# A change to a kernel

A Trainium2 kernel in raw Bass. Each change is traced through the code before it is run; then its result is given, and at the end why.

## The inputs

From the reference program:

~~~python
D_MODEL = 2048
BATCH = 1
SEQ = 256
DEPTH = 1
MIX_WIDTH = D_MODEL
DIFF_WIDTH = MIX_WIDTH // 2
MLA_WIDTH = MIX_WIDTH - DIFF_WIDTH
DH_DIFF = 64
DV_DIFF = 2 * DH_DIFF
H_DIFF = DIFF_WIDTH // DV_DIFF
QK_NOPE = 128
QK_ROPE = 64
QK_HEAD = QK_NOPE + QK_ROPE
V_MLA = 128
H_MLA = MLA_WIDTH // V_MLA
Q_LORA = 512
KV_LORA = 256
ROPE_THETA = 10000.0
D_FF = ((8 * D_MODEL + 3 * 256 - 1) // (3 * 256)) * 256
REL_BUCKETS = 32
REL_MAX_DIST = 128
Q_BLOCK = 128
EPS = 1e-6
Q_DIFF_COLS = H_DIFF * 2 * DH_DIFF
K_DIFF_COLS = H_DIFF * 2 * DH_DIFF
V_DIFF_COLS = H_DIFF * DV_DIFF
IN_COLS = Q_DIFF_COLS + K_DIFF_COLS + V_DIFF_COLS + Q_LORA + KV_LORA + QK_ROPE
CONV_WIDTH = D_MODEL // 2
CONV_K = 3
HEAD_DIM = 128
ATTN_WIDTH = D_MODEL // 2
N_HEADS = ATTN_WIDTH // HEAD_DIM
D_FF_2 = 4 * D_MODEL
BLOCK_Q = 128
SPLIT_SIZES = (CONV_WIDTH, CONV_WIDTH, CONV_WIDTH,
               ATTN_WIDTH, ATTN_WIDTH, ATTN_WIDTH,
               N_HEADS, D_MODEL, D_MODEL)
def setup_inputs(seed=0):
    out = dict(first_inputs(seed))
    for name, value in second_inputs(seed + 1).items():
        if name != "x":
            out[name + "_2"] = value
    return out
def setup_inputs(seed=0):
    import zlib
    import numpy as np
    out = dict(_drawn_inputs(seed))
    spreads = {}
    factors = {'g_norm1': 8.0,
     'g_q_diff': 8.0,
     'g_k_diff': 8.0,
     'lambda_vecs': 8.0,
     'g_subln': 8.0,
     'g_q_a': 8.0,
     'g_kv_a': 8.0,
     'g_q_mla': 8.0,
     'g_k_mla': 8.0,
     'g_norm2': 6.931,
     'g_mix_2': 3.077,
     'b_gate_2': 8.0,
     'g_mlp_2': 15.387,
     'g_final_2': 7.314,
     'b_f_2': 4.275}
    for name, (base, spread) in spreads.items():
        noise = np.random.default_rng([zlib.crc32(name.encode()), seed]).standard_normal(out[name].shape)
        drawn = base * np.exp(spread * noise) if base else spread * noise
        out[name] = __import__('jax').numpy.asarray(drawn.astype(out[name].dtype))
    for name, factor in factors.items():
        out[name] = (out[name] * factor).astype(out[name].dtype)
    return out
~~~

## The kernel

This version passes the check below. Parts that the changes do not touch are left out, as marked.

~~~python
import concourse.bass as bass
from concourse import mybir
from contextlib import ExitStack, contextmanager
import math
import numpy as np
F32 = mybir.dt.float32
F32R = mybir.dt.float32r
ACT = mybir.ActivationFunctionType
ALU = mybir.AluOpType
AX = mybir.AxisListType
P = 128
S = 256
TT = S // P
D = 2048
DC = D // P
NW = 512
UC = 2
DU = 2
# ... lines 19 to 46 left out
NROW1 = sum(k for _, k in ROWS1.values())
NROW2 = sum(k for _, k in ROWS2.values())
# ... lines 49 to 52 left out
NPRO = 32
PRO_RING = 4
GAPS = [0] * 12 + [2 * ((i + 1) * 24 // 39 - i * 24 // 39) for i in range(38)] + [0] * 3 + [2]
LAST_OUT = 2 * len(GAPS) - 1
ORDER = "".join("w" + "a" * g for g in GAPS)
assert len(GAPS) == 54 and sum(GAPS) == 80 - NPRO
# ... lines 59 to 67 left out
WIDE = len(LOAD_OF)
GT2 = PARTS.index("gt2")
assert WIDE == 80 and sum(n for _, _, n in PROLOGUE) == NPRO
S_TURNS = 5
S_STEPS = 4
# ... lines 73 to 95 stand in the diff
    if a < WIDE:
        return [LOAD_OF[a][0]] if last_of_group(a) else []
    return [len(GROUPS) + (a - WIDE) // 4] if a % 4 == 3 else []
def sums_by(a):
    if a < NPRO:
# ... lines 101 to 119 left out
def modulation(u):
    def products(v):
        after = [0, 1] if v == 0 else [v // DU + 1]
        if v == LAST_OUT:
            after = [len(GAPS) - 1]
        elif v % DU or after == [len(GAPS) - 1]:
            after = []
        return [NPRO + LOADS_A.index(k) for j in after if v >= 0 and j < len(LOADS_W) - 1
# ... lines 128 to 133 stand in the diff
    events += [("columns", n) for a in early(u - 1) for n in completed(a)]
    return events + [("part", a) for a in early(u) + products(u)]
def takes_bank(what, n_):
    return what != "part" or (NPRO <= n_ < WIDE and n_ % 2 == 0) or (LEAD <= n_ < NPRO and LOAD_OF[n_][1] == 0)
def banks_of(u):
    return sum(2 if what == "row" else 1 for what, n_ in modulation(u) if takes_bank(what, n_))
def pieces_of(n_):
    kind, k0, n = GROUPS[n_]
    return list(range(k0 // UC, (k0 + n) // UC)) if kind == 1 else []
# ... lines 143 to 145 left out
class Ledger:
# ... lines 147 to 150 left out
    def next(self, kind):
        self.n[kind] = self.n.get(kind, 0) + 1
        return self.value(kind, self.n[kind])
    def value(self, kind, n, times=1):
        if self.i is None or not self.per.get(kind, 0):
            return n
        return n + self.i * (times * self.per[kind])
    def landed(self, ld):
        return self.value("load", 16 * (ld // RAW + 1), 16 // RAW)
    @contextmanager
    def turns(self, i, count, per):
        before = dict(self.n)
        self.i, self.per = i, {"load": per.get("split", 0) // DU, **per}
# ... lines 164 to 169 left out
def build(nc, A, out, scr_bias, scr_x):
    ctx = ExitStack()
    with ctx:
        def sb(name, shape, dt=F32, c=ctx):
            return c.enter_context(nc.sbuf_tensor(name, shape, dt))
        def sem(name):
            return ctx.enter_context(nc.semaphore(name))
        sb("to_line", [P, 96])
        raw = sb("raw", [P, RAW, DU * UC * NW])
        w_hi = sb("w_hi", [P, SPL, UC * NW], F32R)
        w_lo = sb("w_lo", [P, SPL, UC * NW], F32R)
        with ExitStack() as c1:
            xT = sb("xT", [P, DC, S], F32, c1)
            early_mix = sb("early_mix", [P, 2, DU * UC * NW], F32, c1)
        mixT_hi = sb("mixT_hi", [P, DC, S], F32R)
        mixT_lo = sb("mixT_lo", [P, DC, S], F32R)
        with ExitStack() as c1:
            actT_hi = sb("actT_hi", [P, DC, S], F32R, c1)
            actT_lo = sb("actT_lo", [P, DC, S], F32R, c1)
# ... lines 189 to 194 left out
        sb("stretch", [P, 2 * DC * S])
# ... lines 196 to 199 left out
        wide = sb("wide", [P, TT, D])
        work = sb("work", [P, 2, TT * NW])
        stg, sq = work[:, 0, :], work[:, 1, :]
# ... lines 203 to 265 left out
        def mixes1(half_, m, n=1):
# ... lines 267 to 269 left out
        acc = [ctx.enter_context(nc.psum_tensor(f"acc{i}", [P, TT, NW], F32)) for i in range(3)]
        bank = [ctx.enter_context(nc.psum_tensor(f"bank{i}", [P, NW], F32)) for i in range(2)]
# ... lines 272 to 278 left out
        unit_used = sem("unit_used")
# ... lines 280 to 284 left out
        bank_hi = sem("bank_hi")
        tmp_ready = sem("tmp_ready")
        tmp_used = sem("tmp_used")
        stg_ready = sem("stg_ready")
# ... lines 289 to 301 left out
        dch = sem("dch")
# ... lines 303 to 351 left out
        y_ready = sem("y_ready")
        y_scaled = sem("y_scaled")
        y_out = sem("y_out")
        mixed_ready = sem("mixed_ready")
        sums_ready = sem("sums_ready")
# ... lines 357 to 362 stand in the diff
                    -1: [("qkN", 2), ("v", 4)], 0: [("qkT", 2)], 7: [("qk", 1)], 9: [("qkN", 1)], 11: [("qkT", 1)],
                    15: [("qk", 3)], 17: [("qkN", 3)], 19: [("qkT", 3)], 23: [("v", 5)]}.get(v, [])
            w = v - 24
            if w == 7:
                todo.append(("lat0",))
# ... lines 368 to 396 left out
        UNITS = len(SLOTS)
# ... lines 398 to 400 left out
        def _(pe):
            L = Ledger()
            def wait_bank():
# ... lines 404 to 406 left out
                if before:
                    pe.wait_ge(bank_free[b], before if L.i is None else before + L.i * (L.per["bank"] // 2))
# ... lines 409 to 411 left out
            def unit(p, act, k0, first, last, width=NW, todo=()):
                u = L.n.get("unit", 0)
                if first:
# ... lines 415 to 419 left out
                for c in range(UC):
                    for t in range(TT):
                        for s, (x, w) in enumerate(((0, w_hi), (0, w_lo), (1, w_hi))):
                            last_mm = pe.matmul(acc[p][:, t, 0:width], act[x][:, k0 + c, t * P:(t + 1) * P],
                                                w[:, u % SPL, c * NW:c * NW + width],
                                                start=first and c == 0 and s == 0,
                                                stop=last and c == UC - 1 and s == 2)
                last_mm.then_inc(unit_used, 1)
                run(todo)
                modulate()
            opened = [0, 0]
            def part_sums(a):
# ... lines 432 to 442 left out
                begins, ends = (r == 0, r == n_ - 1) if a < NPRO else (a % 2 == 0, a % 2 == 1)
# ... lines 444 to 456 left out
            def part_columns(n_):
                wide_ = n_ < len(GROUPS) and GROUPS[n_][2] == 8
                pe.wait_ge(part_ready, L.value("groups", sums_of(n_), 4))
                b, _ = wait_bank()
# ... lines 461 to 468 left out
            def part_row(n_):
                pe.wait_ge(part_ready, L.value("groups", sums_of(n_), 4))
                for j in range(2):
                    b, _ = wait_bank()
# ... lines 473 to 483 left out
            def modulate():
                for what, n_ in modulation(L.n["unit"] - 1):
                    if what != "part" or n_ < WIDE:
                        {"part": part_sums, "columns": part_columns, "row": part_row}[what](n_)
            ACTT, MIXT = (actT_hi, actT_lo), (mixT_hi, mixT_lo)
# ... lines 489 to 494 left out
            def normT(first=0, last=DC):
                if first == 0:
                    pe.wait_ge(diag_ready, L.next("diag"))
                for k in range(first, last, 2):
                    b, _ = wait_bank()
# ... lines 500 to 505 left out
            def group(p, act, chunks, k0=0, width=NW, at=None, ready=None):
                for j in range(chunks // UC):
                    if ready:
                        ready(j)
                    unit(p, act, k0 + UC * j, j == 0, j == chunks // UC - 1, width)
                    if at and j in at:
                        at[j]()
# ... lines 513 to 516 left out
            def loop(count, per, body):
                with pe.Fori(0, count) as i:
                    with L.turns(i, count, per):
                        body(i)
# ... lines 521 to 524 left out
            def cols_of(a, n):
                pe.wait_ge((rows_in, rows2_in)[a], 16 * (len(ROWS1), len(ROWS2))[a])
                b, _ = wait_bank()
# ... lines 528 to 530 left out
            b, _ = wait_bank()
# ... lines 532 to 534 left out
            def gain_columns():
                pe.wait_ge(gain_in, 16 * 4)
                b, _ = wait_bank()
                pe.matmul(bank[b][:, 0:NW], ones[0:1, :], gains_row[:, 0:NW], start=True, stop=True) \
                    .then_inc(bank_full[b], 1)
            def mirror_chunk(n_):
                pe.wait_ge(bias_in, 16)
                b, _ = wait_bank()
# ... lines 543 to 554 left out
            def qkT(g):
                pe.wait_ge(stg_ready, L.next("stg"))
                for t in range(TT):
                    fills["qk", g, t] = turn(lambda j: stg[:, t * NW + j * P:t * NW + (j + 1) * P], 4)
            def latT(nch):
                pe.wait_ge(stg_ready, L.next("stg"))
# ... lines 561 to 563 left out
            def qkvT(kind, g):
                pe.wait_ge(stg_ready, L.next("stg"))
# ... lines 566 to 640 left out
            for w in range(24, 28):
# ... lines 642 to 650 left out
                for c in range(2):
# ... lines 652 to 656 left out
                    if p == 1:
                        ins.then_inc(unit_used, 1)
# ... lines 659 to 661 left out
                modulate()
            def outputs_taken(h):
                for j in range(UC):
                    taken(fills["out", h + j])
            for u in range(16):
                if u < 4:
                    outputs_taken(UC * u)
                unit((u // 4) % 2, MIXT, UC * (u % 4), u % 4 == 0, u % 4 == 3, todo=window(52 + u) + heads_at(u))
            for g in range(3):
                at = {j: lambda j=j: run(heads_at(16 + j)) for j in range(3)} if g == 0 else None
                group(g % 2, MIXT, 8, k0=8, at=at, ready=(lambda j: outputs_taken(H + UC * j)) if g == 0 else None)
            def group_by_halves(p, act, k0, n):
# ... lines 674 to 676 left out
                for t in range(TT):
                    for j in range(n):
                        if t == 0:
                            pe.wait_ge(lo_ready, L.next("unit"))
                        for c in range(UC):
                            for s, (x, w) in enumerate(((0, w_hi), (0, w_lo), (1, w_hi))):
                                ins = pe.matmul(acc[p][:, t, :], act[x][:, k0 + UC * j + c, t * P:(t + 1) * P],
                                                w[:, (u0 + j) % SPL, c * NW:(c + 1) * NW],
                                                start=j == 0 and c == 0 and s == 0,
                                                stop=j == n - 1 and c == UC - 1 and s == 2)
                        if t == 1:
                            ins.then_inc(unit_used, 1)
# ... lines 689 to 691 left out
            modulate()
# ... lines 693 to 696 left out
            def turn_stage(i=None):
                for k in range(0, 4, 2):
                    turn(lambda j: stg[:, (j % 2) * NW + (k + j // 2) * P:(j % 2) * NW + (k + j // 2 + 1) * P], 4)
            def down(extra, at=None, k0=0, accs=(0, 1)):
                for g in range(4):
                    if g == 0 and extra:
                        extra()
                    group(accs[g % 2], MIXT, 4, k0=k0, at=at(g) if at else None)
            def acc_taken(p):
                m = L.n[("acc", p)]
                L.next(("acc", p))
                pe.wait_ge(acc_free[p], L.value(("acc", p), m))
            def product(dst, x, u, c, first, last):
                for s, (k, w) in enumerate(((0, w_hi), (0, w_lo), (1, w_hi))):
                    ins = pe.matmul(dst, x[k], w[:, u % SPL, c * NW:(c + 1) * NW], start=first and s == 0,
                                    stop=last and s == 2)
                return ins
            def next_slot():
# ... lines 715 to 743 stand in the diff
                    for s, (k, w) in enumerate(((0, w_hi), (0, w_lo), (1, w_hi))):
# ... lines 745 to 758 stand in the diff
                    turn(lambda j: x_res[:, j % 2, (k + j // 2) * P:(k + j // 2 + 1) * P], 4)
            def split_taken():
                n0 = L.n["bank"] - 2
                def f():
                    for n_ in (n0, n0 + 1):
                        m = n_ // 2 + 1
                        pe.wait_ge(bank_free[n_ % 2], m if L.i is None else m + L.i * (L.per["bank"] // 2))
                return f
            group(0, ACTT, DC, at={j: lambda j=j: normT(2 * j + 4, 2 * j + 6) for j in range(6)}, ready=ready)
# ... lines 768 to 789 stand in the diff
            group(0, ACTT, DC)
            group(1, ACTT, DC)
            def last_hidden():
                pe.wait_ge(stg_ready, L.next("stg"))
                turn_stage()
            down(taken_, at=lambda g: {1: last_hidden} if g == 1 else None)
            down(split_taken(), at=lambda g: {1: lambda: x_group(4 + g)} if g else None, k0=4)
            L.n["act"] = F1 // NW
            ready = normed_ready()
            def halfT(k, what):
                src = (sq, stg)[what]
                if k == 0:
                    if what == 0:
                        pe.wait_ge(stg_ready, L.next("stg"))
# ... lines 804 to 807 left out
            for g in range(6):
# ... lines 809 to 817 left out
                group(g % 2, ACTT, DC, at=at, ready=ready if g == 0 else None)
# ... lines 819 to 822 left out
            def forget():
                pe.wait_ge(f_split, 1)
                lgt_wait()
                for k in range(DC):
                    pe.matmul(acc[2][0:2 * H, 0, 0:S], f_both[:, k, :], actT_hi[:, k, :], start=k == 0, stop=False)
                    ins = pe.matmul(acc[2][0:H, 0, 0:S], f_both[:, k, 0:H], actT_lo[:, k, :], start=False,
                                    stop=k == DC - 1)
# ... lines 830 to 850 left out
            for g in range(6):
# ... lines 852 to 854 left out
                group(g % 2, ACTT, DC, at=at)
# ... lines 856 to 920 left out
            pe.wait_ge(mixed_ready, 2 * S_STEPS)
# ... lines 922 to 936 left out
        def _(sp):
            n = [0]
            def load(view, i=None, per=0, width=NW, kind="w"):
# ... lines 940 to 944 left out
                if before:
# ... lines 946 to 949 left out
                    if before[-1] == "w":
                        sem_, m = lo_ready, SPLIT_BY[count - 1]
# ... lines 952 to 957 left out
                    sp.wait_ge(sem_, m if i is None or not step else i * step + m)
# ... lines 959 to 969 left out
            def columns_of(a):
                kind, k0, n_ = GROUPS[LOAD_OF[a][0]]
                r, col, high = LOAD_OF[a][1], kind * D + k0 * P, DC // n_ * P
# ... lines 973 to 987 left out
            def ada(i=None, per=0):
                a = NPRO + LOADS_A.index(n[0])
                if a < WIDE:
                    view, width = columns_of(a)
                    load(view, i, per, width=width, kind="a")
                    return
                r, col = a % 4 * 4 * P, GT2 * D + (a - WIDE) // 4 * NW
                load(A["w_ada"][r:r + 4 * P, bass.ds(col if i is None else i * NW + col, NW)]
                     .rearrange("(k p) n -> p k n", p=P), i, per, kind="a")
            def group(w, row, rows_, col, width=NW, i=None, per=0):
                for r in range(row, row + rows_, 4 * P):
                    load(w[r:r + 4 * P, bass.ds(col, width)].rearrange("(k p) n -> p k n", p=P), i, per, width)
            def loop(count, per, body):
                start = n[0]
                with sp.Fori(0, count) as i:
                    body(i)
                assert n[0] - start == per and per % RAW == 0
                n[0] += (count - 1) * per
            def pairs(w, row, rows_):
                per = rows_ // (4 * P) * 2
                def body(i):
                    for g in range(2):
                        group(w, row, rows_, i * (2 * NW) + g * NW, i=i, per=per)
                loop(D // (2 * NW), per, body)
# ... lines 1012 to 1015 left out
            for _ in range(LEAD):
                early_ada()
            for k0, n_ in SEGMENTS:
                for g in (0, 2, 4):
                    group(A["w_in"], k0 * P, n_ * P, g * NW)
            for g in (1, 3, 5):
                group(A["w_in"], 0, D, g * NW)
            group(A["w_in"], 0, D, LAT)
            group(A["w_in"], 0, D, LAT + NW, width=KV_LORA + ROPE)
            for g in range(4):
                group(A["w_q_b"], 0, Q_LORA, g * 2 * QKH, width=2 * QKH)
            for g in range(2):
                load(A["w_kv_b"][:, g * 2 * NW:(g + 1) * 2 * NW].rearrange("(k p) n -> p k n", p=P), width=2 * NW)
            for row in (0, D // 2):
                for g in range(4):
                    group(A["w_out"], row, D // 2, g * NW)
            def gate_up(col, i=None, per=0):
                group(A["w_gate"], 0, D, col, i=i, per=per)
                group(A["w_up"], 0, D, col, i=i, per=per)
            def down(w, row, i=None, per=0):
# ... lines 1036 to 1048 stand in the diff
                down(A["w_down"], (block_ - 1) * NW)
            gate_up(F1 - NW)
            for block_ in (2, 1):
                down(A["w_down"], F1 - block_ * NW)
            for col in conv_cols:
                group(A["w_in_2"], 0, D, col)
            loop(6, 4, lambda i: group(A["w_in_2"], 0, D, i * NW + 3072, i=i, per=4))
            pairs(A["w_conv_out_2"], 0, D // 2)
            pairs(A["w_attn_out_2"], 0, D // 2)
            def gates(i):
                for g in range(2):
                    if i is None:
# ... lines 1061 to 1066 left out
                    group(A["w_in_2"], 0, D, gcol, i=i, per=8)
            sp.wait_ge(attw_ready, 3 * H)
            gates(None)
            loop(3, 8, gates)
            loop(4, 4, lambda i: group(A["w_mix_out_2"], 0, D, i * NW, i=i, per=4))
            group(A["w_ff1_2"], 0, D, 0)
            def down_of(blocks):
                for g in range(4):
                    for block_ in blocks:
                        load(A["w_ff2_2"][block_ * NW:(block_ + 1) * NW, g * NW:(g + 1) * NW]
                             .rearrange("(k p) n -> p k n", p=P))
            for q in range(F2_PAIRS):
                for r in range(0, D, 4 * P):
                    for block_ in (2 * q + 1, 2 * q + 2):
                        load(A["w_ff1_2"][r:r + 4 * P, block_ * NW:(block_ + 1) * NW]
                             .rearrange("(k p) n -> p k n", p=P))
                down_of((2 * q - 1, 2 * q) if q else (0,))
            group(A["w_ff1_2"], 0, D, F2 - NW)
# ... lines 1085 to 1094 left out
        def _(act):
            L = Ledger()
            def link(ins):
                ins.then_inc(ach, 1)
                act.wait_ge(ach, L.next("ach"))
            def split():
                u = L.n.get("split", 0)
                if u >= UNITS:
                    return
                L.next("split")
                slot = SLOTS[u]
                if slot[0] == "sums":
                    if slot[1] == 1:
                        act.wait_ge(sums_ready, L.next("sums"))
# ... lines 1109 to 1111 left out
                if u >= SPL:
                    act.wait_ge(unit_used, L.value("split", u - SPL + 1))
                if slot[0] == "sums":
# ... lines 1115 to 1131 left out
            def units(n, at=None):
                for j in range(n):
                    unit()
                    if at and j in at:
                        at[j]()
            def sum_ready(ago=0):
                act.wait_ge(unit_used, L.value("unit", L.n["unit"] - ago))
            def next_bank():
# ... lines 1140 to 1142 left out
                act.wait_ge(bank_full[b], m // 2 + 1 if L.i is None else m // 2 + 1 + L.i * (L.per["bank"] // 2))
# ... lines 1144 to 1153 left out
            def bank_hi_to(dst, n=NW):
                b = next_bank()
                L.next("bank_hi")
                act.activation(dst, bank[b][:, 0:n], ACT.Copy).then_inc(bank_hi, 1)
# ... lines 1158 to 1195 left out
            def loop(count, per, body):
                with act.Fori(0, count) as i:
                    with L.turns(i, count, per):
                        body(i)
# ... lines 1200 to 1207 left out
            act.activation(ccol[:, :, 0:1], cols1[:, 0:DC].unsqueeze(2), ACT.Silu).then_inc(c_ready, 1)
            act.wait_ge(x_in, 16)
            x_sums()
            def modulated(q):
                act.wait_ge(mod_ready, 2 * [k0 <= UC * q < k0 + n_ for k0, n_ in SEGMENTS].index(True) + 2)
# ... lines 1213 to 1331 left out
            for u in range(16):
                unit(window(52 + u) + heads_at(u))
                if u % 4 == 3:
                    p, n_ = (u // 4) % 2, u // 4
                    sum_ready()
                    act.activation(wide[:, :, n_ * NW:(n_ + 1) * NW], acc[p][:, :, :], ACT.Copy) \
                        .then_inc(acc_free[p], 1)
            for g in range(4):
# ... lines 1340 to 1343 left out
                if g < 3:
                    units(4, at)
# ... lines 1346 to 1352 left out
            units(2)
# ... lines 1354 to 1364 left out
            def silu_gate(first=False):
                sum_ready()
                if not first:
                    act.wait_ge(stg_ready, L.value("stg", L.n["stg"]))
                act.activation(sq, acc[0][:, :, :].rearrange("p t n -> p (t n)"), ACT.Silu).then_inc(act_ready, 1)
            def hidden_hi(k0=0):
                for k in (k0, k0 + 2):
                    bank_hi_to(mixT_hi[:, k:k + 2, :].rearrange("p k s -> p (k s)"))
            L.n["stg"] = 4 + 2 + 4 + 4
            units(16, {**{j: lambda j=j: scaled2(j + 2) for j in range(6)},
# ... lines 1375 to 1387 stand in the diff
                act.wait_ge(unit_used, L.value("unit", L.n["unit"] - 1))
                act.activation(sq[:, 0:NW], acc[2][:, 0, :], ACT.Copy).then_inc(first_saved, 1)
# ... lines 1390 to 1400 stand in the diff
            units(24, {7: silu_gate, 20: lambda: hidden_hi(4)})
            L.next("stg")
            def x_scaled(g, gain):
                for k in (2 * g, 2 * g + 1):
                    scaled(k, cols2[:, ROWS2[gain][0]:])
            for g in range(4):
                units(2, {0: lambda g=g: group_sums(g - 1), 1: lambda g=g: x_scaled(g - 1, "gmix")} if g else None)
# ... lines 1408 to 1419 left out
            def see_banks(n):
                for _ in range(n):
                    next_bank()
            for g in range(6):
# ... lines 1424 to 1433 left out
                units(8, at)
# ... lines 1435 to 1446 left out
            for g in range(6):
# ... lines 1448 to 1455 left out
                units(8, at)
# ... lines 1457 to 1473 left out
            for u in range(16):
                unit()
                if u % 4 == 3:
                    p = (u // 4) % 2
                    sum_ready()
                    act.activation(wide[:, :, (u // 4) * NW:(u // 4 + 1) * NW], acc[p][:, :, :], ACT.Copy) \
                        .then_inc(acc_free[p], 1)
                run(heads_at(u, 1))
            for g in range(4):
                units(4, {j: lambda j=j: run(heads_at(16 + j, 1)) for j in range(3)} if g == 0 else None)
# ... lines 1484 to 1486 left out
            def gates(i):
                for p in range(2):
                    units(8)
                    act.wait_ge(gb_used, i * 2 + (p + 1))
                    act.activation(stg, stg, ACT.Sigmoid).then_inc(act_ready, 1)
            loop(2, {"unit": 16, "split": 16}, gates)
# ... lines 1493 to 1495 left out
            for g in range(4):
                units(8, {3: lambda g=g: merged_hi(g - 1)} if g else None)
                act.wait_ge(gb_used, 4 + g + 1)
                act.activation(stg, stg, ACT.Sigmoid).then_inc(act_ready, 1)
            for g in range(4):
                units(8, {1: lambda g=g: group_sums(g - 1), 3: lambda g=g: x_scaled(g - 1, "gmlp")} if g else
# ... lines 1502 to 1516 left out
            def up_stage():
                act.wait_ge(up_summed, L.next("up"))
                relu_square(stg, stg)
            def gate_stage():
                act.wait_ge(gate_summed, L.next("gate"))
                relu_square(sq, sq)
            def last_stage():
                sum_ready()
                relu_square(stg, acc[2][:, :, :].rearrange("p t n -> p (t n)"))
            units(8, {0: lambda: group_sums(3), 1: lambda: x_scaled(3, "gmlp")})
# ... lines 1527 to 1533 stand in the diff
                units(at + 4 * n, {at - 5: lambda: save_first(False), at - 1: up_stage, at + 1: gate_stage,
                                   at + (2 * n if q else 3 * n) - 1: lambda: hidden_hi(k0 + 4),
                                   at + (3 * n if q else 4 * n) - 1: lambda: hidden_hi(k0)})
            units(8 + 16, {7: last_stage, 16: lambda: hidden_hi(0)})
            for g in range(4):
                units(2, {0: lambda g=g: group_sums(g - 1)} if g else None)
# ... lines 1540 to 1553 left out
        def _(pool):
            made = {"r": 0, "c": 0}
            def link(ins):
                made["c"] += 1
                ins.then_inc(pch, 1)
                pool.wait_ge(pch, made["c"])
# ... lines 1560 to 1602 left out
                        inv_rms(*sizes[s[0]])
            pool.wait_ge(lgt_full, H)
            pool.wait_ge(o_ready, H)
            pool.dma_start(bf[:, :], A["b_f_2"][0, :].partition_broadcast(P)).then_inc(bf_in, 16)
            pool.dma_start(x_res[:, :, :], A["x"][0, :, :].rearrange("(t p) n -> p t n", p=P)).then_inc(xb_in, 16)
# ... lines 1608 to 1613 stand in the diff
            pool.dma_start(f_raw[:, :, :], A["w_in_2"][:, IN2_F:IN2_F + H].rearrange("(k p) n -> p k n", p=P)) \
                .then_inc(f_in, 16)
            pool.wait_ge(facc_done, 1)
            pool.dma_start(x_res[:, :, :].rearrange("p t n -> p (t n)"), scr_x).then_inc(xb_in, 16)
            inv_rms(D, TT)
            pool.dma_start(grow, A["g_final_2"].partition_broadcast(P)).then_inc(gt_in, 16)
            for _ in range(TT):
                inv_rms(D, 1)
        @block.vector
        def _(dve):
            L = Ledger()
            def link(ins):
                ins.then_inc(dch, 1)
                dve.wait_ge(dch, L.next("dch"))
            def split():
                u = L.n.get("split", 0)
                if u >= UNITS:
                    return
                slot = SLOTS[u]
                n = UC * NW
                if slot[0] == "pair":
                    dve.wait_ge(lo_ready, L.value("split", u - 1))
                    sums(LOADS_W[slot[1]], LOADS_W[slot[3]])
                if slot[0] == "sums":
# ... lines 1638 to 1643 left out
                dve.wait_ge(hi_ready, L.next("split"))
                dve.tensor_tensor(w_lo[:, u % SPL, 0:n], src, w_hi[:, u % SPL, 0:n].bitcast(F32),
                                  ALU.subtract).then_inc(lo_ready, 1)
            def sums(gate, up):
                g0, g1 = (raw[:, gate % RAW, c * NW:(c + 1) * NW] for c in (2, 3))
                u0, u1 = (raw[:, up % RAW, c * NW:(c + 1) * NW] for c in (2, 3))
                t1, t3, t2, t4 = (tsum[:, h, c * NW:(c + 1) * NW] for h in range(2) for c in range(2))
                dve.wait_ge(raw_in[gate % RAW], L.landed(gate))
                dve.wait_ge(raw_in[up % RAW], L.landed(up))
# ... lines 1653 to 1661 left out
            def unit(todo=()):
                split()
# ... lines 1664 to 1670 left out
            def part_products(a):
# ... lines 1672 to 1684 left out
                dve.wait_ge(part_ready, L.value("groups", sums_by(a), 4))
# ... lines 1686 to 1706 left out
            def part_columns(n_):
# ... lines 1708 to 1712 left out
                dst, sums, bias = mcol[:, kind, at_(0)], bank[b][:, 0:width], cols[:, at_(rows_[name][0])]
# ... lines 1714 to 1725 left out
            def part_row(n_):
                for j in range(2):
                    b = next_bank()
                    if n_ < len(GROUPS):
                        dve.wait_ge(gt1_bias, 16)
                        at_ = GROUPS[n_][1] * P + j * NW
                        dst, sums = grow[:, at_:at_ + NW], bank[b][:, :]
                    else:
                        dve.wait_ge(gt2_bias, 16)
                        at_ = (n_ - len(GROUPS)) * NW + j * S
                        dst, sums = grow[:, bass.ds(at_ if L.i is None else L.i * NW + at_, S)], bank[b][:, 0:S]
                    link(dve.tensor_tensor(dst, sums, dst, ALU.add))
                    dve.sem_inc(bank_free[b], 1)
            def units(n, at=None):
                for j in range(n):
                    unit()
                    if at and j in at:
                        at[j]()
            def sum_ready():
                dve.wait_ge(unit_used, L.value("unit", L.n["unit"]))
            def free(p):
                dve.sem_inc(acc_free[p], 1)
            def next_bank():
# ... lines 1749 to 1751 left out
                dve.wait_ge(bank_full[b], m // 2 + 1 if L.i is None else m // 2 + 1 + L.i * (L.per["bank"] // 2))
# ... lines 1753 to 1756 left out
            def bank_lo_to(lo, hi, n=NW):
                b = next_bank()
                dve.wait_ge(bank_hi, L.next("bank_hi"))
# ... lines 1760 to 1778 left out
            ACTT, MIXT = (actT_hi, actT_lo), (mixT_hi, mixT_lo)
# ... lines 1780 to 1820 left out
            def loop(count, per, body):
                with dve.Fori(0, count) as i:
                    with L.turns(i, count, per):
                        body(i)
# ... lines 1825 to 1884 left out
            def qkN(g):
                p = 1 - g // 2
                r = inv_rms()
                dve.tensor_tensor(stg.rearrange("p (a d) -> p a d", d=64),
                                  acc[p][:, :, :].rearrange("p t (a d) -> p (t a) d", d=64),
                                  r[:, 0:16].unsqueeze(2).broadcast_to([P, 16, 64]), ALU.mult).then_inc(stg_ready, 1)
                dve.wait_ge(stg_ready, L.next("stg"))
                free(p)
                inv_rms_used()
            def lat(p, width):
# ... lines 1895 to 1898 left out
                ins.then_inc(stg_ready, 1)
                dve.wait_ge(stg_ready, L.next("stg"))
# ... lines 1901 to 1913 left out
            def qbN(g):
# ... lines 1915 to 1926 left out
                rope(x4, [two(turns_q[:, n_, :, :]) for n_ in range(4)], d4, 4, lambda v: v.rearrange("p (t h d) -> p t h d", t=TT, h=2)) \
                    .then_inc(stg_ready, 1)
# ... lines 1929 to 1934 left out
            def kvbN(g):
# ... lines 1936 to 1944 left out
                ins.then_inc(stg_ready, 1)
                dve.wait_ge(stg_ready, L.next("stg"))
# ... lines 1947 to 2022 left out
            def add_first_half(g):
# ... lines 2024 to 2027 left out
                link(dve.tensor_tensor(x_res[:, :, cols], x_res[:, :, cols], wide[:, :, cols], ALU.add))
            for g in range(3):
# ... lines 2030 to 2033 left out
                units(4, at)
# ... lines 2035 to 2040 left out
            def last_unit():
                split()
# ... lines 2043 to 2061 left out
            split()
            for k in range(0, 4, 2):
                split_tmp_to(ACTT, k)
            def hidden():
                sum_ready()
                dve.tensor_tensor(stg, sq, acc[1][:, :, :].rearrange("p t n -> p (t n)"), ALU.mult) \
                    .then_inc(stg_ready, 1)
                dve.wait_ge(stg_ready, L.next("stg"))
                free(1)
            def gate_taken():
                dve.wait_ge(act_ready, L.next("act"))
                free(0)
            def hidden_lo(k0=0):
                for k in (k0, k0 + 2):
                    bank_lo_to(mixT_lo[:, k:k + 2, :].rearrange("p k s -> p (k s)"),
                               mixT_hi[:, k:k + 2, :].rearrange("p k s -> p (k s)"))
            def add_down(dst, g, p=None):
                p = g % 2 if p is None else p
                sum_ready()
                link(dve.tensor_tensor(dst[:, :, g * NW:(g + 1) * NW], dst[:, :, g * NW:(g + 1) * NW],
                                       acc[p][:, :, :], ALU.add))
                free(p)
            def mix_pair(j, mixes):
                k0 = 4 * j + 2
                dve.wait_ge(tmp_used, L.n["tmp"])
                x5, x7, x6, x3 = (mixed[:, n, :] for n in range(4))
                a11, a12, a21, a22 = (pairT[:, c, t * P:(t + 1) * P] for t in range(TT) for c in range(2))
                link(dve.tensor_tensor(pairT, actT_hi[:, k0:k0 + 2, :].bitcast(F32),
                                       actT_lo[:, k0:k0 + 2, :].bitcast(F32), ALU.add))
                dve.tensor_tensor(x7, a11, a21, ALU.subtract)
                link(dve.tensor_tensor(x5, a22, a21, ALU.subtract))
                link(dve.scalar_tensor_tensor(out=x6, in0=x5, scalar=-1.0, in1=a11, op0=ALU.mult, op1=ALU.subtract))
                link(dve.tensor_tensor(x3, x6, a12, ALU.add))
                src = mixed.rearrange("p n s -> p (n s)")
                hi, lo = (mixes(half_, 4 * j, 4) for half_ in range(2))
# ... lines 2097 to 2121 stand in the diff
                sum_ready()
                dve.wait_ge(first_saved, L.next("first"))
                link(dve.tensor_tensor(halves[0], halves[2], acc[2][:, 1, :], ALU.add))
                free(2)
            def third_sums():
                b7 = next_bank()
                link(dve.tensor_tensor(halves[3], halves[0], bank[b7][:, :], ALU.add))
                dve.sem_inc(bank_free[b7], 1)
                b5 = next_bank()
                dve.tensor_tensor(halves[0], halves[0], bank[b5][:, :], ALU.add)
                link(dve.tensor_tensor(halves[1], halves[3], bank[b5][:, :], ALU.add))
                dve.sem_inc(bank_free[b5], 1)
            def up_sum():
# ... lines 2135 to 2137 left out
                dve.wait_ge(up_summed, L.next("up"))
                free(1)
            def gate_sum():
                sum_ready()
                dve.tensor_tensor(sq, sq, acc[0][:, :, :].rearrange("p t n -> p (t n)"), ALU.add) \
                    .then_inc(gate_summed, 1)
                dve.wait_ge(gate_summed, L.next("gate"))
                free(0)
            def hidden_product():
# ... lines 2147 to 2163 stand in the diff
            def add_gated(g, src):
                cols = slice(g * NW, (g + 1) * NW)
                for t in range(TT):
                    ins = dve.tensor_tensor(wide[:, t, cols], src[:, t, :], grow[:, cols], ALU.mult)
                link(ins)
                if src is not wide_groups[g]:
                    free(g % 2)
                link(dve.tensor_tensor(x_res[:, :, cols], x_res[:, :, cols], wide[:, :, cols], ALU.add))
            wide_groups = [wide[:, :, g * NW:(g + 1) * NW] for g in range(4)]
            at = {9 + g: lambda g=g: add_gated(g, wide_groups[g]) for g in range(4)}
            units(16, {8: gate_taken, **at})
            hidden()
            for last in (False, True):
                for g in range(4):
                    units(2)
                    sum_ready()
                    add_gated(g, acc[g % 2])
                    if last:
                        group_ready()
                    if last and g:
                        x_split(ACTT, g - 1)
                    if not last and g == 1:
                        hidden_lo(4)
            dve.sem_inc(gt_used, 1)
            link(dve.memset(cc[:, :, 0:2], 0.0))
            def conv_prod(p):
                sum_ready()
                dve.tensor_tensor(sq, stg, acc[p][:, :, :].rearrange("p t n -> p (t n)"), ALU.mult) \
                    .then_inc(stg_ready, 1)
                dve.wait_ge(stg_ready, L.next("stg"))
# ... lines 2194 to 2220 left out
            for g in range(6):
                at = {}
                if g == 0:
                    at[1] = lambda: [x_split(ACTT, 3), keep_inv_rms(r_mix, r_mix2)]
# ... lines 2225 to 2307 left out
            def gate(p, n_):
# ... lines 2309 to 2446 left out
~~~

## The check

Each version is built for the chip and then run in the instruction-level simulator with its race detector on. The run must end, and the outputs must be finite and agree with the reference within bounds. A version can fail by a data race, a semaphore race, a deadlock, NaN or inf, wrong values, a read of memory that it has not written, or a refusal by the build. The simulator fills memory that was never written with NaN and refuses most reads of bytes that still belong to an earlier tile. The race detector takes semaphore waits and drains, with what follows from them, as order. Queue order serves between TensorE's matmuls and transposes, except in the row-tile case below; on another engine it does not order a compute instruction's write after an earlier compute instruction's read, whatever the distance. It also counts as data races, when nothing orders them, two engines on one PSUM bank and 32-partition quadrant, reads included; two matmuls from different row tiles of one tiling mode into one bank and quadrant; and two Pool instructions in which different Q7 cores both read or both write the same 16 partitions, the cores being counted from each operand's start partition. A wait on an engine's compute instruction covers its earlier compute instructions. Most reads of SBUF or PSUM bytes last written under another tensor's name are refused, padding included.

## Change 1, to the kernel above

~~~diff
--- before.py
+++ after.py
@@ -73,23 +73,27 @@
 S_SLOTS = 6 * S_STEPS + 8
 F2_PAIRS = F2 // NW // 2 - 1
 F2_LOAD = len(LOADS_W) - 8 * (F2 // NW)
-S_LOADS = [len(GAPS) + 8 + 4 * 12 + 12 * t for t in range(S_TURNS)]
+F1_LOAD = len(GAPS) + 8
+S_LOADS = [F1_LOAD + 12 * t + 4 for t in range(4)]
+S_LOADS += [F1_LOAD + 4 * 12 + 12 * t for t in range(S_TURNS)]
 S_LOADS += [F2_LOAD + 4] + [F2_LOAD + 16 + 16 * q for q in range(F2_PAIRS - 1)]
 def slots():
-    slots_, split_by, w = [], {}, 0
+    slots_, split_by, events, w = [], {}, [], 0
     while w < len(LOADS_W):
         if w not in S_LOADS:
             slots_ += [("half", w, 0), ("half", w, 1)]
+            events += [DU * w, DU * w + 1]
             split_by[w] = len(slots_)
             w += 1
             continue
-        for _ in range(S_STEPS):
+        for _ in range(S_STEPS if w >= F1_LOAD + 4 * 12 else S_STEPS // 2):
             slots_ += [("pair", w, 1, w + 1), ("sums", 1), ("sums", 0), ("quarter", w + 1, 3), ("half", w + 1, 0),
                        ("half", w, 0)]
+            events += [DU * w, DU * w + 1, DU * w + 2, DU * w + 3, None, None]
             split_by[w], split_by[w + 1] = len(slots_), len(slots_) - 1
             w += 2
-    return slots_, split_by
-SLOTS, SPLIT_BY = slots()
+    return slots_, split_by, events
+SLOTS, SPLIT_BY, EVENTS = slots()
 def last_of_group(a):
     return LOAD_OF[a][1] == GROUPS[LOAD_OF[a][0]][2] - 1
 def completed(a):
@@ -128,6 +132,9 @@
                 for k in range(LOADS_W[j] + 1, LOADS_W[j + 1])]
     def early(v):
         return [LEAD + 1 + v] if 0 <= v < NPRO - LEAD - 1 else []
+    u = EVENTS[u]
+    if u is None:
+        return []
     events = [("row", n) for a in products(u - 4) for n in completed(a) if n < len(GROUPS) and GROUPS[n][0] == 2]
     events += [("row" if n >= len(GROUPS) else "columns", n)
                for a in products(u - 2) for n in completed(a) if n >= len(GROUPS) or GROUPS[n][0] != 2]
@@ -357,6 +364,7 @@
         first_saved = sem("first_saved")
         gate_summed = sem("gate_summed")
         up_summed = sem("up_summed")
+        wide_cleared = sem("wide_cleared")
         def window(v):
             todo = {-7: [("mirror", 0)], -6: [("mirror", 1)], -5: [("qk", 0), ("mirror", 2)], -4: [("mirror", 3)],
                     -3: [("mirror", 4), ("qkN", 0), ("qk", 2)], -2: [("mirror", 5), ("qkT", 0)],
@@ -715,29 +723,44 @@
                 u = L.n["unit"]
                 pe.wait_ge(lo_ready, L.next("unit"))
                 return u
-            def strassen(mixes):
+            def strassen(mixes, plain=0):
                 tok = lambda k, t: [a[:, k, t * P:(t + 1) * P] for a in ACTT]
-                for j in range(S_STEPS):
+                def ends(ins):
+                    ins.then_inc(unit_used, 1)
+                    modulate()
+                for j in range(plain):
+                    for p in (0, 1):
+                        if j == 0:
+                            acc_taken(p)
+                        for h in range(DU):
+                            u = next_slot()
+                            for c in range(UC):
+                                for t in range(TT):
+                                    ins = product(acc[p][:, t, :], tok(4 * j + 2 * h + c, t), u, c,
+                                                  j == 0 and h == 0 and c == 0, False)
+                            ends(ins)
+                for j in range(plain, S_STEPS):
                     k0, k1 = 4 * j + 2, 4 * j + 3
                     x5, x7, x6, x3 = [[mixes(half_, 4 * j + n) for half_ in range(2)] for n in range(4)]
-                    first, last = j == 0, j == S_STEPS - 1
+                    opens, first, last = j == plain, j == 0, j == S_STEPS - 1
+                    if opens:
+                        acc_taken(2)
                     if first:
-                        acc_taken(2)
                         acc_taken(0)
                     u = next_slot()
-                    product(acc[2][:, 0, :], tok(k0, 0), u, 0, first, last)
-                    product(acc[0][:, 0, :], tok(k1, 0), u, 1, first, False).then_inc(unit_used, 1)
+                    product(acc[2][:, 0, :], tok(k0, 0), u, 0, opens, last)
+                    ends(product(acc[0][:, 0, :], tok(k1, 0), u, 1, first, False))
                     u = next_slot()
-                    product(acc[2][:, 1, :], x6, u, 0, first, last)
-                    product(acc[0][:, 1, :], tok(k1, 1), u, 1, first, False).then_inc(unit_used, 1)
-                    if first:
+                    product(acc[2][:, 1, :], x6, u, 0, opens, last)
+                    ends(product(acc[0][:, 1, :], tok(k1, 1), u, 1, first, False))
+                    if opens:
                         b7, _ = wait_bank()
                         b5, _ = wait_bank()
                     u = next_slot()
-                    ins = product(bank[b7][:, :], x7, u, 1, first, last)
+                    ins = product(bank[b7][:, :], x7, u, 1, opens, last)
                     if last:
                         ins.then_inc(bank_full[b7], 1)
-                    product(bank[b5][:, :], x5, u, 0, first, last).then_inc(unit_used, 1)
+                    ends(product(bank[b5][:, :], x5, u, 0, opens, last))
                     if first:
                         acc_taken(1)
                     u = next_slot()
@@ -745,14 +768,14 @@
                         ins = pe.matmul(acc[1][:, 0, :], x3[k], w[:, u % SPL, 0:NW], start=first and s == 0, stop=False)
                         if s == 0 and last:
                             ins.then_inc(bank_full[b5], 1)
-                    ins.then_inc(unit_used, 1)
+                    ends(ins)
                     for p in (1, 0):
                         u = next_slot()
                         for c in range(UC):
                             for t in range(TT):
                                 ins = product(acc[p][:, t, :], tok(4 * j + c, t), u, c,
                                               first and c == 0 and p == 1 and t == 1, last and c == 1)
-                        ins.then_inc(unit_used, 1)
+                        ends(ins)
             def x_group(n):
                 pe.wait_ge(xg_ready, n)
                 for k in range(4 * ((n - 1) % 4), 4 * ((n - 1) % 4) + 4, 2):
@@ -768,22 +791,15 @@
             group(1, ACTT, DC)
             pe.wait_ge(stg_ready, L.next("stg"))
             turn_stage()
-            def ffn1(i):
-                taken_ = split_taken()
-                group(0, ACTT, DC)
-                group(1, ACTT, DC)
-                down(taken_)
-                pe.wait_ge(stg_ready, L.next("stg"))
-                turn_stage()
-            turn_ = {"unit": 24, ("acc", 0): 3, ("acc", 1): 3, "stg": 1}
-            loop(3, {**turn_, "bank": 4, "groups": 1, "load": 16}, ffn1)
-            ffn1(None)
             pe.wait_ge(mixed_ready, S_STEPS)
-            def ffn1s(i):
-                strassen(mixes1)
+            def ffn1s(i, plain=0):
+                strassen(mixes1, plain)
                 down(None, accs=(2, 1))
                 pe.wait_ge(stg_ready, L.next("stg"))
                 turn_stage()
+            loop(3, {"unit": S_SLOTS - 4, ("acc", 0): 1, ("acc", 1): 3, ("acc", 2): 3, "stg": 1, "bank": 6, "groups": 1},
+                 lambda i: ffn1s(i, S_STEPS // 2))
+            ffn1s(None, S_STEPS // 2)
             loop(S_TURNS - 1, {"unit": S_SLOTS, ("acc", 0): 1, ("acc", 1): 3, ("acc", 2): 3, "stg": 1, "bank": 4}, ffn1s)
             ffn1s(None)
             taken_ = split_taken()
@@ -1036,13 +1052,7 @@
                 for g in range(4):
                     load(w[bass.ds(row, 4 * P), g * NW:(g + 1) * NW].rearrange("(k p) n -> p k n", p=P), i, per)
             gate_up(0)
-            def ffn1_with_gate2(i):
-                gate_up(i * NW + NW, i, 16)
-                down(A["w_down"], i * NW, i, 16)
-            loop(3, 16, ffn1_with_gate2)
-            gate_up(4 * NW)
-            down(A["w_down"], 3 * NW)
-            for block_ in range(5, 5 + S_TURNS):
+            for block_ in range(1, 5 + S_TURNS):
                 for r in range(0, D, 4 * P):
                     for w in (A["w_gate"], A["w_up"]):
                         load(w[r:r + 4 * P, block_ * NW:(block_ + 1) * NW].rearrange("(k p) n -> p k n", p=P))
@@ -1375,13 +1385,6 @@
                        7: lambda: silu_gate(first=True)})
             L.next("stg")
             hidden_hi()
-            def ffn1(i):
-                units(24, {7: silu_gate})
-                L.next("stg")
-                hidden_hi()
-            turn_ = {"unit": 24, "split": 24, "stg": 1, "bank_hi": 2}
-            loop(3, {**turn_, "bank": 4, "load": 16}, ffn1)
-            ffn1(None)
             def save_first(read=True):
                 if read:
                     act.wait_ge(stg_ready, L.value("stg", L.n["stg"]))
@@ -1390,11 +1393,15 @@
             def silu_sum():
                 act.wait_ge(gate_summed, L.next("gate"))
                 act.activation(sq, sq, ACT.Silu).then_inc(act_ready, 1)
-            def ffn1s(i):
+            def ffn1s(i, plain=0):
                 skip_banks(2)
-                units(S_SLOTS, {6 * S_STEPS - 5: save_first, 6 * S_STEPS: silu_sum})
+                n = 6 * S_STEPS - 2 * plain
+                units(n + 8, {n - 5: save_first, n: silu_sum})
                 L.next("stg")
                 hidden_hi()
+            loop(3, {"unit": S_SLOTS - 4, "split": S_SLOTS - 4, "load": 16, "stg": 1, "bank_hi": 2, "bank": 6, "sums": 2,
+                     "gate": 1}, lambda i: ffn1s(i, S_STEPS // 2))
+            ffn1s(None, S_STEPS // 2)
             loop(S_TURNS - 1, {"unit": S_SLOTS, "split": S_SLOTS, "load": 12, "stg": 1, "bank_hi": 2, "bank": 4,
                                "sums": S_STEPS, "gate": 1}, ffn1s)
             ffn1s(None)
@@ -1527,7 +1534,7 @@
             act.wait_ge(r_kept, 2)
             relu_stage()
             hidden_sq()
-            L.n["up"] = S_TURNS
+            L.n["up"] = S_TURNS + 4
             for q in range(F2_PAIRS):
                 skip_banks(2)
                 k0, at, n = 8 * ((q + 1) % 2), 6 * S_STEPS, 4 if q else 2
@@ -1608,6 +1615,7 @@
             inv_rms(D, TT)
             pool.wait_ge(xg_ready, 4)
             pool.dma_start(grow, b_ada("gt2").partition_broadcast(P)).then_inc(gt2_bias, 16)
+            pool.memset(wide[:, :, :], 0.0).then_inc(wide_cleared, 1)
             inv_rms(D, TT)
             pool.wait_ge(gt_used, 1)
             pool.dma_start(scr_x, x_res[:, :, :].rearrange("p t n -> p (t n)")).then_inc(x_saved, 16)
@@ -2097,25 +2105,9 @@
                 link(dve.tensor_copy(hi, src))
                 dve.tensor_tensor(lo, src, hi.bitcast(F32), ALU.subtract).then_inc(mixed_ready, 1)
             units(16, {**{j: lambda j=j: split_tmp_to(ACTT, 2 * j + 4) for j in range(6)}, 8: gate_taken,
-                       9: lambda: link(dve.memset(wide[:, :, :], 0.0))})
+                       **{7 + 2 * j: lambda j=j: mix_pair(j, mixes1) for j in range(S_STEPS)}})
+            dve.wait_ge(wide_cleared, 1)
             hidden()
-            hidden_lo()
-            def ffn1(i):
-                units(16, {8: gate_taken})
-                hidden()
-                for g in range(4):
-                    units(2)
-                    add_down(wide, g)
-                hidden_lo()
-            turn_ = {"unit": 24, "split": 24, "act": 1, "stg": 1, "bank_hi": 2}
-            loop(3, {**turn_, "bank": 4, "load": 16, "groups": 1, "dch": 4 + 2 + 12}, ffn1)
-            units(16, {8: gate_taken, **{10 + 2 * j: lambda j=j: mix_pair(j, mixes1) for j in range(3)}})
-            hidden()
-            for g in range(4):
-                units(2)
-                add_down(wide, g)
-                if g == 0:
-                    mix_pair(3, mixes1)
             hidden_lo()
             halves = [v[:, t * NW:(t + 1) * NW] for v in (stg, sq) for t in range(TT)]
             def second_sum():
@@ -2147,17 +2139,21 @@
                 dve.wait_ge(act_ready, L.next("act"))
                 dve.tensor_tensor(stg, sq, stg, ALU.mult).then_inc(stg_ready, 1)
                 L.next("stg")
-            def strassen():
-                at = 6 * S_STEPS
+            def strassen(plain=0):
+                at = 6 * S_STEPS - 2 * plain
                 units(at, {at - 5: second_sum, at - 4: third_sums, at - 2: up_sum, at - 1: gate_sum})
-            def ffn1s(i):
-                strassen()
+            def ffn1s(i, plain=0):
+                strassen(plain)
                 for g in range(4):
                     units(2)
                     add_down(wide, g, (2, 1)[g % 2])
                     if g == 0:
                         hidden_product()
                 hidden_lo()
+            loop(3, {"unit": S_SLOTS - 4, "split": S_SLOTS - 4, "load": 16, "act": 1, "stg": 1, "bank_hi": 2, "bank": 6,
+                     "dch": 4 + 3 + 2 * 2 + 12 + 2, "first": 1, "gate": 1, "up": 1, "groups": 1},
+                 lambda i: ffn1s(i, S_STEPS // 2))
+            ffn1s(None, S_STEPS // 2)
             loop(S_TURNS - 1, {"unit": S_SLOTS, "split": S_SLOTS, "load": 12, "act": 1, "stg": 1, "bank_hi": 2, "bank": 4,
                                "dch": 4 + 3 + 2 * S_STEPS, "first": 1, "gate": 1, "up": 1}, ffn1s)
             ffn1s(None)
~~~

### Trace

1. The hunks, in order.
- Tables: `S_LOADS` gains four starts at `F1_LOAD + 12t + 4`. `slots()` emits two pair groups for those and returns `EVENTS`.
- `modulation(u)` maps `u` through `EVENTS`; `None` gives nothing.
- New semaphore `wide_cleared`.
- PE: `strassen(mixes, plain)` has plain steps first, and `modulate()` now follows every unit. It touches acc0, acc1, acc2 and both banks. The plain `ffn1` turns become `ffn1s(i, 2)`.
- SP: blocks 1 to 9 are all unrolled, gate and up interleaved.
- ACT: plain turns removed; `n = 20`; `L.n["up"]` is now `S_TURNS + 4`.
- Pool: a memset of `wide` after the `gt2` DMA.
- DVE: four `mix_pair` calls move to units 7, 9, 11, 13; the memset goes; the turns are rewritten with new per-trip counts.

2. Load order. Before the feed-forward: 24 + 8 + 4 + 2 + 16 = 54 loads, which is `len(GAPS)`. `gate_up(0)` takes 54 to 61, so `F1_LOAD` = 62. Block 1 loads gate and up at 62 to 69, then down at 70 to 73. Its pair region starts at 66: pairs (66,67) and (68,69). Block 2 starts at 74, pairs from 78; the fourth at 98, pairs from 102. The full turns start at 110. After two pair groups `w` is 70, not in `S_LOADS`, so down loads become halves. Order and table agree.

3. Slots against units. A turn has 4 loads × 2 = 8 plain slots, 2 × 6 = 12 pair slots, 4 × 2 = 8 down slots: 28, which is `S_SLOTS - 4`. PE runs `plain` 2 × 2 accumulators × 2 halves = 8, then 12, then 8. ACT runs `n + 8` = 28. DVE runs `units(20)` and four `units(2)`. All agree. In the plain part `h` walks the halves of one load and the moving order is gate then up, as SP loads them; token chunks are `4j + 2h + c`, covering 0 to 7. Pairs then cover 8 to 15.

4. Do the accumulation flags survive? Plain: `start` only at j = 0, h = 0, c = 0, s = 0, once for each `t`, and each `acc[p][:, t, :]` is its own 2 KiB bank. At j = 2, `first` is False, so acc0 and acc1 continue. `opens` is True, so acc2, b7 and b5 start there. Stops come at j = 3. The plain products enter exactly where the passing version already adds chunks `4j` and `4j+1`; `gate_sum` adds acc0 over both `t`. The PSUM page of the Trainium skill says a matmul without the first flag adds where the bit is set, which is the case for acc0 and acc1 here.

5. Accumulator releases. Per turn: acc0 once, acc1 once plus g = 1 and 3, acc2 once plus g = 0 and 2. That is 1, 3, 3, as the loop dictionary says. `acc_taken` is called once for each of 0 and 1 in the plain part, and `if first` is not met afterwards. acc2 is taken under `opens`. No count is taken twice.

6. Callbacks. With n = 20, the last pair group is units 14 to 19. Unit 15 completes acc2; ACT `save_first` at 15 and DVE `second_sum` at 15 match. Bank b7 completes in unit 16, `third_sums` sits at 16, and b5's increment comes from unit 17's first matmul, which PE issues without needing that callback, since acc1 was taken in the plain part. `up_sum` at 18 and `gate_sum` at 19 match p = 1 then 0. The wait for b5 cannot block PE's unit 17, provided w_hi and w_lo for it are split ahead; the relative positions equal those of the full turn.

7. Can a row event fall while b7 and b5 are open? PE takes them after unit 9 of the turn and DVE frees them after unit 16. A `part_row` inside would ask for the same bank and hang. Event numbers relative to the turn: 0 to 7 plain, 8 to 15 pairs, 16 to 23 down. The row follows the fourth `a` load of the turn by `products(u - 2)`. If the four loads are spread over twelve w loads, for example after loads 2, 5, 8, 11, products fall at events 2, 8, 14, 20 and the row at 22; after 0, 3, 6, 9 the row is at 18. Both are in the down part. The placing is in left-out lines 59 to 67. Only a placing that puts the row after unit 9 and up to unit 16 would hang, and the printed lines do not show one.

8. Bank counts. Per turn two for b7 and b5, two for the row, two for `turn_stage`: 6. PE, ACT and DVE all state 6; ACT skips two and counts the row's through its unit. The total is even, so bank parity repeats. In the last five turns modulation now runs on PE too, but no `a` remains; the count of 4 there stays.

9. Other per-trip values. `dch`: add_down 4, sums and halves 3, pair sums 2 × 2, products 12, row 2: 25, built from the old terms 4 + 2 + 12 and 3 + 2 per step. Loads: 12 w + 4 a = 16. `sums` 2, `gate` 1, `up` 1, `first` 1. ACT reads `up` only later, so 4 + 5 = `S_TURNS + 4` is right. PE's dictionary lacks "load", but PE skips parts of `n_ >= WIDE` and `part_row` uses "groups" only.

10. Raw ring. A pair keeps `w` resident until the sixth slot and `w+1` until the fifth. Does a part product demand a load blocked behind them? At event 2w+2 DVE wants an `a` after `w+2`. With a ring of four, the occupant displaced by that `a` is `w` only if another `a` stands between `w+1` and `w+2`. Spacing of about three w loads excludes this; the ring size and exact order are left out. SP's unrolled waits use absolute `SPLIT_BY`, which was recomputed.

11. `mix_pair` moved earlier. It reads `actT` chunks up to 15; `split_tmp_to(ACTT, 2j + 4)` for j = 0 to 5 finishes by unit 5, the first pair is after unit 7. `dve.wait_ge(tmp_used, L.n["tmp"])` makes these splits complete before it reads them. PE waits `mixed_ready >= 4` before the first turn. Where `mixes1` and `tsum` lie is left out; `mixes1` already coexisted with down products in the old fourth turn, while `tsum` beside part products is new and cannot be checked.

12. Pool memset of `wide`. The last accesses before it: ACT's copies and DVE's `add_first_half`, whose last read is the add into `x_res`. Pool has `pool.wait_ge(xg_ready, 4)`, so it follows that add if DVE raises this count behind it. DVE waits `wide_cleared` before `hidden()`, ahead of the first `add_down(wide, ...)`. The memset is on SBUF, legal for Pool, and the core-to-partition map is the same for both sides. The following `inv_rms` is only delayed, no cycle. Whether ACT's `group_sums` uses `wide` as scratch is not shown.

13. Loop edges. Split look-ahead from one trip enters the next turn's plain halves; the fourth turn has the same shape, so the trace of trip 0 holds for trips 0 to 2. The fourth, unrolled, looks ahead to the real pair slots of load 110.

14. Weighing. No printed line yields a fault, and all counts agree. The riskiest new access is Pool's write of `wide`, closed by `xg_ready >= 4` before it and `wide_cleared` after it. What remains is the left-out placing of the gt2 loads (hang) and of `tsum`. The forecast is that the version passes.

Verdict before the run: it passes the check (chance of passing: 73 in 100).

### Result

The version passed the check.

## Why change 1 passed

A near version failed with a data race:

~~~text
RaceCondition: Single-core race (core 0)
READ(work) without proper synchronization with prior op WRITE(work) which is DVE instruction #1636, but this READ is only synchronized with DVE instructions through #1632.
Prior Instruction I-19959 : DVE TensorTensor wait:S[bank_full0]>=123 out=[dt.float32@work_set:[[2048, 128], [1, 512]]] in=[dt.float32@work_set:[[2048, 128], [1, 512]], dt.float32@bank0_set:[[512, 128], [1, 512]]] op=AluOpType.add 
Current Instruction I-15354 : ACT Activation wait:S[up_summed]>=6 out=[dt.float32@work_set:[[2048, 128], [1, 512]]] in=[dt.float32@work_set:[[2048, 128], [1, 512]], 0, dt.float32@kpe_set+64:[[128, 128], [1, 1]], 0] func=ActivationFunctionType.Relu 
~~~

From that version to this one:

~~~diff
--- before.py
+++ after.py
@@ -1535,5 +1535,5 @@
             relu_stage()
             hidden_sq()
-            L.n["up"] = S_TURNS
+            L.n["up"] = S_TURNS + 4
             for q in range(F2_PAIRS):
                 skip_banks(2)
~~~

The change lets `strassen` run in nine turns before the second feed-forward: `loop(3, ...)` and `ffn1s(None, S_STEPS // 2)` make four, and the older `loop(S_TURNS - 1, ...)` and `ffn1s(None)` make five. DVE's `up_sum` raises `up_summed` once in each, so the count is 9 before the first `F2_PAIRS` turn. ACT never counts these increments. It sets its ledger by hand, and `L.n["up"] = S_TURNS + 4` gives 9, so the first `up_stage` waits for 10, the new sum.

The near version kept `S_TURNS`, which is 5. Its first wait was `up_summed>=6`, exactly the wait in the message, and it had been met since the sixth of these nine turns. ACT's Relu could therefore read `work` before DVE's add of a PSUM bank into it, #1636, was ordered; ACT was synchronized only through #1632. That add is likely one of the `third_sums` lines. Before the change 5 was right, because only five turns used `up_sum`.

The rule comes from the code and the message: a wait orders a read only if its value can be reached by nothing earlier than the producing increment.

The trace in hindsight. The forecast was right. Step 9 decided it: `4 + 5 = S_TURNS + 4` is the value the near version lacked, though the step did not say what a low value would expose. The steps that bear on the verdict hold. One condition in step 10 is too narrow: with a ring of four, another `a` between `w` and `w+1`, or a second one between `w+2` and `w+3`, would also make an `a` after `w+2` displace `w`; the spacing of about three loads that the step assumes excludes these as well. Step 7 (placing of the gt2 loads), step 10 (ring size and load order), step 11 (place of `tsum`) and step 12 (the increment of `xg_ready`, and `group_sums` on `wide`) rested on left-out lines. The pass shows that none of these doubts is a fault the simulator finds in this version; it settles nothing about the chip.

To carry over. When turns that raise a semaphore are added ahead of an engine that sets its ledger for that semaphore by a constant, recount all earlier increments and check that the first wait needs the new one.
